# A change to a kernel

A Trainium2 kernel in raw Bass. Each change is traced through the code before it is run; then its result is given, and at the end why.

## The inputs

From the reference program:

~~~python
D_MODEL = 4096
BATCH = 1
SEQ = 256
DEPTH = 1
D_MIX = D_MODEL
W_CONV = D_MIX // 2
CONV_GROUPS = 16
CONV_K = 3
N_HEADS = 16
HEAD_DIM = (D_MIX - W_CONV) // N_HEADS
N_KV = 4
GQA = N_HEADS // N_KV
W_ATT = N_HEADS * HEAD_DIM
W_KV = N_KV * HEAD_DIM
L_CMP = 32
D_CMP = 16
L_SLC = 64
N_SEL = 16
N_LOCAL = 2
WIN = 512
Q_BLOCK = 128
SEL_Q_CHUNK = 32
N_BRANCH = 3
DEEPNORM_ALPHA = (2 * DEPTH) ** 0.25
DEEPNORM_BETA = (8 * DEPTH) ** -0.25
LN_EPS = 1e-5
NEG = -1e30
BIG = 1e9
SPLIT_SIZES = (W_CONV, W_CONV, W_CONV, W_CONV,
               W_ATT,
               W_KV, W_KV, W_KV, W_KV, W_KV, W_KV,
               W_ATT,
               N_HEADS * N_BRANCH)
N_IN = sum(SPLIT_SIZES)
kernel_name = "hymba_conv_nsa_deepnorm"
_drawn_inputs = setup_inputs
def setup_inputs(seed: int = 0) -> dict:
    key = jax.random.key(seed)
    ks = jax.random.split(key, 12)
    f32 = jnp.float32
    def nrm(k, shape, s):
        return jax.random.normal(k, shape, f32) * s
    return {
        "x": nrm(ks[0], (BATCH, SEQ, D_MODEL), 1.0),
        "w_in": nrm(ks[1], (DEPTH, D_MODEL, N_IN), D_MODEL ** -0.5),
        "conv_w": nrm(ks[2], (DEPTH, CONV_K, W_CONV), CONV_K ** -0.5),
        "cmp_pos_k": nrm(ks[3], (DEPTH, L_CMP, HEAD_DIM), 0.2),
        "cmp_w1_k": nrm(ks[4], (DEPTH, L_CMP * HEAD_DIM, HEAD_DIM), (L_CMP * HEAD_DIM) ** -0.5),
        "cmp_w2_k": nrm(ks[5], (DEPTH, HEAD_DIM, HEAD_DIM), HEAD_DIM ** -0.5),
        "cmp_pos_v": nrm(ks[6], (DEPTH, L_CMP, HEAD_DIM), 0.2),
        "cmp_w1_v": nrm(ks[7], (DEPTH, L_CMP * HEAD_DIM, HEAD_DIM), (L_CMP * HEAD_DIM) ** -0.5),
        "cmp_w2_v": nrm(ks[8], (DEPTH, HEAD_DIM, HEAD_DIM), HEAD_DIM ** -0.5),
        "w_out": nrm(ks[9], (DEPTH, D_MIX, D_MODEL), D_MIX ** -0.5 * DEEPNORM_BETA),
        "ln_g": 1.0 + nrm(ks[10], (DEPTH, D_MODEL), 0.02),
        "ln_b": nrm(ks[11], (DEPTH, D_MODEL), 0.02),
    }
def setup_inputs(seed=0):
    import zlib
    import numpy as np
    out = dict(_drawn_inputs(seed))
    spreads = {}
    factors = {'cmp_pos_k': 8.0,
     'cmp_w1_k': 5.151,
     'cmp_w2_k': 5.103,
     'cmp_pos_v': 5.001,
     'ln_g': 2.853,
     'ln_b': 2.87}
    for name, (base, spread) in spreads.items():
        noise = np.random.default_rng([zlib.crc32(name.encode()), seed]).standard_normal(out[name].shape)
        drawn = base * np.exp(spread * noise) if base else spread * noise
        out[name] = __import__('jax').numpy.asarray(drawn.astype(out[name].dtype))
    for name, factor in factors.items():
        out[name] = (out[name] * factor).astype(out[name].dtype)
    return out
~~~

## The kernel

This version passes the check below. Parts that the changes do not touch are left out, as marked.

~~~python
from contextlib import ExitStack
import numpy as np
import concourse.bass as bass
from concourse import mybir
F32 = mybir.dt.float32
F32R = mybir.dt.float32r
BF16 = mybir.dt.bfloat16
ALU = mybir.AluOpType
ACT = mybir.ActivationFunctionType
AX = mybir.AxisListType
P = 128
D = 4096
T = 256
TT = T // P
KT = D // P
W = 512
WC = 2048
HD = 128
NKV = 4
GQA = 4
WKV = NKV * HD
LC, DC = 32, 16
NC = T // DC - LC // DC + 1
SCALE = float(HD) ** -0.5
ALPHA = 2.0 ** 0.25
EPS = 1e-5
NEG = -1e30
C_H, C_BG, C_CG, C_ZC, C_Q = (WC * i for i in range(5))
C_KCMP = 5 * WC
C_VCMP = C_KCMP + WKV
C_KV = C_VCMP + WKV
C_ZA = C_KV + 4 * WKV
C_GATE = C_ZA + WC
NG = 48
GK = 2
GC = KT // GK
RING = 4
AHEAD = RING - 1
PRO = 2 * GC + 2 + 8
CH = 7
TURN = CH * GC
OUT0 = PRO + NKV * TURN
NOUT = D // W
LAST = OUT0 + NOUT * GC
assert TURN % RING == 0 and GC % RING == 0
ZA, KV, Q, H, CG, ZC, BG = range(CH)
PAIR = (1, 0, 1, 0, 1, 0, 2)
I_CMP, I_S, I_T, I_V, PERIOD = 54, 56, 60, 63, 10
I_U = CH * GC - 14
COLS = {ZA: C_ZA, Q: C_Q, H: C_H, CG: C_CG, ZC: C_ZC, BG: C_BG}
FW = 1024
FIN = T // P * D // FW
FIN_POOL = (1, 4)
FIN_DVE = tuple(i for i in range(FIN) if i not in FIN_POOL)
class Signal:
    def __init__(self, sem, per=0, before=0):
        self.sem, self.per, self.before = sem, per, before
    def at(self, g, k):
        return g * self.per + (self.before + k)
def chunk_done(g, c):
    return g * TURN + (PRO + GC * (c + 1))
def landed_at(n, g=0, per=TURN):
    first, twice = PRO + KV * GC, GC // RING
    if n >= OUT0:
        extra, again = NKV * twice, 0
    else:
        extra, again = min(max((n - first) // RING + 1, 0), twice), twice
    return g * (16 * (per // RING + again)) + 16 * (n // RING + 1 + extra)
def over_keys(m):
    return m[:, :, :].rearrange("p r (t a) -> p (r t) a", a=1).to_broadcast([P, GQA * TT, NC])
def build(nc, x, w_in, conv_w, pos_k, w1_k, w2_k, pos_v, w1_v, w2_v, w_out, ln_g, ln_b, out):
    x, out = x[0], out[0]
    w_in, conv_w, w_out = w_in[0], conv_w[0], w_out[0]
    pos, w1, w2 = (pos_k[0], pos_v[0]), (w1_k[0], w1_v[0]), (w2_k[0], w2_v[0])
    with ExitStack() as ctx:
        top = [(nc.sbuf_base + 31) // 32 * 32]
        def region(kib):
            at = top[0]
            top[0] += int(kib * 1024)
            return at
        def place(name, shape, dt, at):
            return nc.alloc_sbuf_tensor_at(name, shape, dt, offset=at)
        def own(name, shape, dt):
            size = int(np.prod(shape[1:])) * (2 if dt == BF16 else 4)
            return place(name, shape, dt, region((size + 31) // 32 * 32 / 1024))
        r_x = region(64)
        xt_hi = place("xt_hi", [P, KT, T], F32R, r_x)
        xt_lo = place("xt_lo", [P, KT, T], F32R, r_x + 32 * 1024)
# ... lines 89 to 91 left out
        r_m = region(64)
# ... lines 93 to 96 left out
        a_hi = place("a_hi", [P, 2, 2, NKV, T], F32R, r_m + 32 * 1024)
        a_lo = place("a_lo", [P, 2, 2, NKV, T], F32R, r_m + 48 * 1024)
        raw = [own(f"raw{i}", [P, GK * W], F32) for i in range(RING)]
        w_hi = [own(f"w_hi{i}", [P, GK * W], F32R) for i in range(RING)]
        w_lo = [own(f"w_lo{i}", [P, GK * W], F32R) for i in range(RING)]
        r_s = top[0]
# ... lines 103 to 105 left out
        q_t = own("q_t", [P, GQA, T], F32)
# ... lines 107 to 121 left out
        gates = own("gates", [P, TT, NG], F32)
        gates_g = own("gates_g", [P, TT, GQA * 3], F32)
        kc = own("kc", [P, NKV, NC], F32)
        kc_g = own("kc_g", [P, NC], F32)
# ... lines 126 to 139 left out
        conv_rows = place("conv_rows", [48, P], F32, r_s + 8 * 1024)
        pos_sb = place("pos_sb", [P, 2, 2, HD], F32, r_s + 9 * 1024)
        w2_sb = place("w2_sb", [P, 2, HD], F32, r_s + 11 * 1024)
        hid = place("hid", [P, 2, NC, NKV], F32, r_s + 12 * 1024)
# ... lines 144 to 150 left out
        bank = [ctx.enter_context(nc.psum_tensor(f"bank{i}", [P, W], F32)) for i in range(8)]
        def sem(name):
            return ctx.enter_context(nc.semaphore(name))
        landed = [sem(f"landed{i}") for i in range(RING)]
        s_hi = sem("s_hi")
        s_lo = sem("s_lo")
        s_used = sem("s_used")
        s_const = sem("s_const")
        s_pool = sem("s_pool")
        s_small = sem("s_small")
        x_in = [sem(f"x_in{i}") for i in range(4)]
        xt_ps, xt_h, xt_l = sem("xt_ps"), sem("xt_h"), sem("xt_l")
        taps_ps, taps_in = sem("taps_ps"), sem("taps_in")
        a_in = sem("a_in")
        a_ps, a_h, a_l = sem("a_ps"), sem("a_h"), sem("a_l")
        gates_in = sem("gates_in")
        hid_in = sem("hid_in")
        c_ps, c_in = sem("c_ps"), sem("c_in")
# ... lines 169 to 215 left out
        block = ctx.enter_context(nc.Block())
        def as_f32(ap):
            return ap.bitcast(F32)
        @block.sync
        def _(sp):
            def load(slot, src, shape):
                k, c = shape
                dst = raw[slot][:, 0:k * c].rearrange("p (k c) -> p k c", k=k)
                sp.dma_start(dst, src).then_inc(landed[slot], 16)
            def rows(w, r0, n, c0, width):
                return w[bass.ds(r0, n * P), bass.ds(c0, width)].rearrange("(k p) c -> p k c", p=P)
            n = 0
            for q in range(4):
                cols = slice(q * D // 4, (q + 1) * D // 4)
                sp.dma_start(x_tok[:, :, cols], x[:, cols].rearrange("(t p) c -> p t c", p=P)
                             ).then_inc(x_in[q], 16)
                if n < RING:
                    for _ in range(2):
                        load(n % RING, rows(w_in, n * GK * P, GK, C_KCMP, W), (GK, W))
                        n += 1
            for n in range(RING, 2 * GC):
                sp.wait_ge(s_lo, n - AHEAD)
                c0 = C_KCMP if n < GC else C_VCMP
                load(n % RING, rows(w_in, n % GC * GK * P, GK, c0, W), (GK, W))
            for j in range(2):
                n = 2 * GC + j
                sp.wait_ge(s_lo, n - AHEAD)
                load(n % RING, rows(w_in, j * 16 * P, 16, C_GATE, NG), (16, NG))
            for j in range(8):
                n = 2 * GC + 2 + j
                sp.wait_ge(s_lo, n - AHEAD)
                load(n % RING, rows(w1[j // 4], j % 4 * 8 * HD, 8, 0, HD), (8, HD))
# ... lines 248 to 281 left out
        def _(pool):
            pool.dma_start(conv_rows[:, :], conv_w.rearrange("k (b c) -> (k b) c", c=P)
                           ).then_inc(s_small, 16)
            for i in range(2):
                for a in range(P // DC):
                    pool.dma_start(pos_sb[a * DC:(a + 1) * DC, i],
                                   pos[i].rearrange("(h b) d -> b h d", h=2)).then_inc(s_small, 16)
                pool.dma_start(w2_sb[:, i], w2[i]).then_inc(s_small, 16)
            pool.memset(ident[:, :], 0.0).then_inc(s_pool, 1)
            pool.memset(causal[:, :], 0.0).then_inc(s_pool, 1)
            pool.memset(c_neg[:, :, :], 0.0).then_inc(s_pool, 1)
            pool.memset(c_ok[:, :, :], 1.0).then_inc(s_pool, 1)
            pool.wait_ge(s_pool, 4)
            pool.affine_select(out=ident[:, :], in_=ident[:, :], compare_op=ALU.not_equal, fill=1.0,
                               base=0, pattern=[[-1, P]], channel_multiplier=1).then_inc(s_const, 1)
            pool.affine_select(out=causal[:, :], in_=causal[:, :], compare_op=ALU.is_ge, fill=NEG,
                               base=0, pattern=[[-1, P]], channel_multiplier=1).then_inc(s_const, 1)
            for m, fill in ((c_neg, NEG), (c_ok, 0.0)):
                pool.affine_select(out=m[:, :, :], in_=m[:, :, :], compare_op=ALU.is_ge, fill=fill,
                                   base=-(LC - 1), pattern=[[P, TT], [-DC, NC]],
                                   channel_multiplier=1).then_inc(s_const, 1)
            pool.wait_ge(s_const, 4)
            pool.tensor_copy(ident_b[:, :], ident[:, :]).then_inc(s_const, 1)
            pool.wait_ge(c_in, 2)
            pool.wait_ge(gates_in, 2)
            pool.wait_ge(taps_in, 1)
            with pool.Fori(0, NKV) as g:
                pool.wait_ge(cv.sem, cv.at(g, 0))
                for dst, src in ((kc_g[:, :], kc[:, bass.ds(g, 1), :]),
                                 (vc_g[0:NC, :], vc[0:NC, bass.ds(g, 1), :])):
                    pool.tensor_copy(dst, src.rearrange("p a n -> p (a n)")).then_inc(group_in.sem, 1)
                pool.tensor_copy(taps_g[:, :, :], taps[:, :, bass.ds(g * 4, 4)]).then_inc(group_in.sem, 1)
                pool.tensor_copy(gates_g[:, :, :], gates[:, :, bass.ds(g * (3 * GQA), 3 * GQA)]
                                 ).then_inc(group_in.sem, 1)
            pool.wait_ge(s_used, OUT0)
            for dst, src in ((gamma, ln_g), (beta, ln_b)):
                pool.dma_start(dst[:, :], src.to_broadcast([P, D])).then_inc(norm_in, 16)
            with pool.Fori(0, NOUT // 2) as c2:
                for b in range(2):
                    pool.wait_ge(y_sum, c2 * 4 + (2 * b + 2))
                    pool.dma_start(x_res[b][:, :, :],
                                   x[:, bass.ds(c2 * (2 * W) + b * W, W)].rearrange(
                                       "(t p) c -> p t c", p=P)).then_inc(res_in[b], 16)
            for i in FIN_POOL:
                t, c0 = divmod(i * FW, D)
                pool.wait_ge(n_gamma, i + 1)
                v = y[:, t, c0:c0 + FW]
                pool.tensor_tensor(v, v, beta[:, c0:c0 + FW], ALU.add).then_inc(n_out_p, 1)
        @block.scalar
        def _(act):
            def split(n, g=0, per=TURN):
                s = n % RING
                act.wait_ge(landed[s], landed_at(n, g, per))
                if n >= RING:
                    act.wait_ge(s_used, g * per + (n - AHEAD))
                act.activation(w_hi[s][:, :], raw[s][:, :], ACT.Copy).then_inc(s_hi, 1)
            def split_small(n, width):
                s = n % RING
                act.wait_ge(landed[s], landed_at(n))
                act.wait_ge(s_used, n - AHEAD)
                act.activation(w_hi[s][:, 0:width], raw[s][:, 0:width], ACT.Copy).then_inc(s_hi, 1)
            def x_high(q):
                for b in range(4):
                    act.wait_ge(xt_ps, 4 * q + b + 1)
                    k = 8 * q + 2 * b
                    act.activation(xt_hi[:, k:k + 2, :], bank[4 + b][:, :].rearrange(
                        "p (k t) -> p k t", k=2), ACT.Copy).then_inc(xt_h, 1)
            def a_high(i):
                for b in range(4):
                    act.wait_ge(a_ps, 4 * i + b + 1)
                    h, g0 = b // 2, b % 2 * 2
                    act.activation(a_hi[:, i, h, g0:g0 + 2, :], bank[4 + b][:, :].rearrange(
                        "p (g t) -> p g t", g=2), ACT.Copy).then_inc(a_h, 1)
# ... lines 355 to 357 left out
            for i in range(2 * GC + 10):
                n = i + AHEAD
                if i < GC and i % 4 == 2 and i < GC - 2:
                    x_high(i // 4 + 1)
                if i == GC + 4:
                    a_high(0)
                if i == 2 * GC + 2:
                    for t in range(TT):
                        act.wait_ge(s_used, 2 * GC + 2)
                        act.activation(gates[:, t, :], bank[t][:, 0:NG], ACT.Sigmoid
                                       ).then_inc(gates_in, 1)
                    a_high(1)
                if n < 2 * GC:
                    split(n)
                elif n < 2 * GC + 2:
                    split_small(n, 16 * NG)
                elif n < PRO:
                    split_small(n, 8 * HD)
            for i in range(2):
                act.wait_ge(s_used, 2 * GC + 2 + 4 * (i + 1))
                act.activation(hid[:, i].rearrange("p n g -> p (n g)"), bank[2 + i][:, 0:NC * NKV],
                               ACT.Silu).then_inc(hid_in, 1)
            for n in range(PRO, PRO + AHEAD):
                split(n)
            def evacuate(dst, func, c, g, done):
                act.wait_ge(s_used, chunk_done(g, c))
                for t in range(TT):
                    act.activation(dst[:, t, :], bank[2 * PAIR[c] + t][:, :], func
                                   ).then_inc(done.sem, 1)
# ... lines 387 to 455 left out
        def _(dve):
            def split(n, g=0, per=TURN, width=GK * W):
                s = n % RING
                dve.wait_ge(s_hi, g * per + (n + 1))
                dve.tensor_tensor(w_lo[s][:, 0:width], raw[s][:, 0:width], as_f32(w_hi[s][:, 0:width]),
                                  ALU.subtract).then_inc(s_lo, 1)
            def low(dst, src, high, done):
                dve.tensor_tensor(dst, src, as_f32(high), ALU.subtract).then_inc(done, 1)
            def x_low(q):
                for b in range(4):
                    dve.wait_ge(xt_h, 4 * q + b + 1)
                    k = 8 * q + 2 * b
                    low(xt_lo[:, k:k + 2, :], bank[4 + b][:, :].rearrange("p (k t) -> p k t", k=2),
                        xt_hi[:, k:k + 2, :], xt_l)
            def a_low(i):
                for b in range(4):
                    dve.wait_ge(a_h, 4 * i + b + 1)
                    h, g0 = b // 2, b % 2 * 2
                    low(a_lo[:, i, h, g0:g0 + 2, :], bank[4 + b][:, :].rearrange("p (g t) -> p g t", g=2),
                        a_hi[:, i, h, g0:g0 + 2, :], a_l)
            def a_tokens(i):
                for t in range(TT):
                    dve.wait_ge(s_used, GC * (i + 1))
                    for h in range(2):
                        last = dve.tensor_tensor(
                            a_tok[:, i, h, t, :].rearrange("p (g d) -> p g d", g=NKV),
                            bank[2 * i + t][:, :].rearrange("p (g d) -> p g d", g=NKV),
                            pos_sb[:, i, h:h + 1, :].to_broadcast([P, NKV, HD]), ALU.add)
                        last.then_inc(a_in, 1)
# ... lines 485 to 490 left out
            for i in range(2 * GC + 10):
                n = i + AHEAD
                if i < GC and i % 4 == 2 and i < GC - 2:
                    x_low(i // 4 + 1)
# ... lines 495 to 497 left out
                if i == GC + 2:
                    dve.wait_ge(taps_ps, 1)
                    dve.tensor_copy(taps[:, :, :].rearrange("p k b -> p (k b)"), bank[6][:, 0:48]
                                    ).then_inc(taps_in, 1)
                if i == GC + 4:
                    a_low(0)
                if i == 2 * GC:
                    a_tokens(1)
                if i == 2 * GC + 2:
                    a_low(1)
                if n < 2 * GC:
                    split(n)
                elif n < 2 * GC + 2:
                    split(n, width=16 * NG)
                elif n < PRO:
                    split(n, width=8 * HD)
            dve.wait_ge(c_ps, 1)
            dve.tensor_copy(kc[:, :, :].rearrange("p g n -> p n g"),
                            bank[6][:, 0:NC * NKV].rearrange("p (n g) -> p n g", g=NKV)).then_inc(c_in, 1)
            dve.wait_ge(c_ps, 2)
            dve.tensor_copy(vc[0:NC, :, :], bank[7][0:NC, :].rearrange("p (g d) -> p g d", g=NKV)
                            ).then_inc(c_in, 1)
            for n in range(PRO, PRO + AHEAD):
                split(n)
            def gate(g):
                dve.wait_ge(s_used, chunk_done(g, -1))
                dve.wait_ge(zc_tok.sem, zc_tok.at(g, 0))
                for t in range(TT):
                    dve.tensor_tensor(tok_b[:, t, :], bank[4 + t][:, :], tok_b[:, t, :], ALU.mult
                                      ).then_inc(g_tok.sem, 1)
# ... lines 528 to 534 left out
            def conv_low(g, block0):
                for b in range(2):
                    dve.wait_ge(y_hi.sem, y_hi.at(g, b + 1))
                    at = bass.ds(block0 + 2 * b, 2)
                    low(mix_lo[:, at, :], conv[:, 2 * b:2 * b + 2, :], mix_hi[:, at, :], y_lo.sem)
# ... lines 540 to 696 left out
        def _(pe):
            def granule(s, hi, lo, k0, pair, width, tiles, first, last):
                for k in range(tiles):
                    wh = w_hi[s][:, k * width:(k + 1) * width]
                    wl = w_lo[s][:, k * width:(k + 1) * width]
                    for t in range(TT):
                        xh, xl = (m[:, k0 + k, t * P:(t + 1) * P] for m in (hi, lo))
                        acc = bank[2 * pair + t][:, 0:width]
                        pe.matmul(acc, xh, wl, start=first and k == 0, stop=False)
                        pe.matmul(acc, xh, wh, start=False, stop=False)
                        mm = pe.matmul(acc, xl, wh, start=False, stop=last and k == tiles - 1)
                mm.then_inc(s_used, 1)
            def transpose(dst, src):
                rows = src.shape[0]
                return pe.transpose(dst, src, ident[0:rows, 0:rows])
            def x_transposes(q):
                pe.wait_ge(x_in[q], 16)
                for b in range(4):
                    if q:
                        pe.wait_ge(xt_l, 4 * (q - 1) + b + 1)
                    for k in range(2):
                        kt = 8 * q + 2 * b + k
                        for t in range(TT):
                            last = transpose(bank[4 + b][:, k * T + t * P:k * T + (t + 1) * P],
                                             x_tok[:, t, kt * P:(kt + 1) * P])
                    last.then_inc(xt_ps, 1)
            def a_transposes(i):
                pe.wait_ge(a_in, 4 * i + 4)
                for b in range(4):
                    if i == 0:
                        pe.wait_ge(xt_l, 12 + b + 1)
                    else:
                        pe.wait_ge(a_l, b + 1)
                    h = b // 2
                    for gg in range(2):
                        g = b % 2 * 2 + gg
                        for t in range(TT):
                            last = transpose(bank[4 + b][:, gg * T + t * P:gg * T + (t + 1) * P],
                                             a_tok[:, i, h, t, g * HD:(g + 1) * HD])
                    last.then_inc(a_ps, 1)
            def chunk_granules(base, g, per, hi, lo, pair, steps):
                for j in range(GC):
                    steps(j)
                    n = base + j
                    pe.wait_ge(s_lo, g * per + (n + 1))
                    granule(n % RING, hi, lo, GK * j, pair, W, GK, j == 0, j == GC - 1)
            pe.wait_ge(s_const, 5)
            x_transposes(0)
            def chunk0_steps(j):
                if j % 4 == 2 and j < GC - 2:
                    x_transposes(j // 4 + 1)
                pe.wait_ge(xt_l, j + 1)
            def chunk1_steps(j):
                if j == 2:
                    pe.wait_ge(s_small, small)
                    pe.wait_ge(xt_l, 16)
                    transpose(bank[6][:, 0:48], conv_rows[:, :]).then_inc(taps_ps, 1)
                if j == 4:
                    pe.wait_ge(taps_in, 1)
                    a_transposes(0)
            chunk_granules(0, 0, 0, xt_hi, xt_lo, 0, chunk0_steps)
            chunk_granules(GC, 0, 0, xt_hi, xt_lo, 1, chunk1_steps)
            pe.wait_ge(a_in, 4)
            for j in range(2):
                n = 2 * GC + j
                pe.wait_ge(s_lo, n + 1)
                granule(n % RING, xt_hi, xt_lo, 16 * j, 0, NG, 16, j == 0, j == 1)
            a_transposes(1)
            pe.wait_ge(a_in, 8)
            for i in range(2):
                for j in range(4):
                    n = 2 * GC + 2 + 4 * i + j
                    pe.wait_ge(s_lo, n + 1)
                    pe.wait_ge(a_l, 4 * i + 4)
                    for k in range(8):
                        pos_in = 8 * j + k
                        h = pos_in // DC
                        tokens = slice(pos_in, pos_in + DC * (NC - 1) + 1, DC)
                        ah, al = (m[:, i, h, :, tokens].rearrange("p g n -> p n g") for m in (a_hi, a_lo))
                        wh, wl = (m[n % RING][:, k * HD:(k + 1) * HD] for m in (w_hi, w_lo))
                        acc = bank[2 + i][:, 0:NC * NKV].rearrange("p (n g) -> p n g", g=NKV)
                        pe.matmul(acc, wh, al, start=pos_in == 0, stop=False)
                        pe.matmul(acc, wh, ah, start=False, stop=False)
                        mm = pe.matmul(acc, wl, ah, start=False, stop=pos_in == LC - 1)
                    mm.then_inc(s_used, 1)
            pe.wait_ge(hid_in, 1)
            pe.wait_ge(a_l, 8)
            pe.matmul(bank[6][:, 0:NC * NKV], w2_sb[:, 0, :], hid[:, 0].rearrange("p n g -> p (n g)"),
                      start=True, stop=True).then_inc(c_ps, 1)
            pe.wait_ge(hid_in, 2)
            for g in range(NKV):
                mm = pe.matmul(bank[7][0:NC, g * HD:(g + 1) * HD], hid[:, 1, :, g], w2_sb[:, 1, :],
                               start=True, stop=True)
            mm.then_inc(c_ps, 1)
            def gate_transposes(g):
                pe.wait_ge(cv.sem, cv.at(g, 0))
                pe.wait_ge(g_tok.sem, g_tok.at(g, 2))
                for b in range(2):
                    for f in range(2):
                        for t in range(TT):
                            last = transpose(bank[6 + b][:, f * T + t * P:f * T + (t + 1) * P],
                                             tok_b[:, t, (2 * b + f) * P:(2 * b + f + 1) * P])
                    last.then_inc(g_ps.sem, 1)
            def heads_transposes(done):
                for b in range(2):
                    for f in range(2):
                        for t in range(TT):
                            last = transpose(bank[6 + b][:, f * T + t * P:f * T + (t + 1) * P],
                                             tok_a[:, t, (2 * b + f) * P:(2 * b + f + 1) * P])
                    last.then_inc(done.sem, 1)
            def group_steps(g, i):
                if i == 3:
                    gate_transposes(g)
                if i == GC * (ZA + 1) + 3:
# ... lines 811 to 825 left out
                if i == I_CMP:
                    pe.wait_ge(q_in.sem, q_in.at(g, 2))
                    pe.wait_ge(group_in.sem, group_in.at(g, 4))
                    for r in range(GQA):
                        for t in range(TT):
                            c0 = (r * TT + t) * 16
                            mm = pe.matmul(bank[7][:, c0:c0 + NC], q_t[:, r, t * P:(t + 1) * P], kc_g[:, :],
# ... lines 833 to 881 left out
            pe.wait_ge(c_in, 2)
            pe.wait_ge(gates_in, 2)
# ... lines 884 to 888 left out
            def out_steps(j):
                if j == 14:
                    pe.wait_ge(y_lo.sem, y_lo.at(NKV, 2))
# ... lines 892 to 895 left out
NAMES = ["x", "w_in", "conv_w", "cmp_pos_k", "cmp_w1_k", "cmp_w2_k", "cmp_pos_v", "cmp_w1_v",
         "cmp_w2_v", "w_out", "ln_g", "ln_b"]
def kernel(**inputs):
# ... lines 899 to 902 left out
    for name in NAMES:
        a = np.ascontiguousarray(inputs[name])
        arrays[f"in_{name}"] = a
        args.append(nc.dram_tensor(f"in_{name}", a.shape, mybir.dt.from_np(a.dtype),
                                   kind="ExternalInput").ap())
    o = nc.dram_tensor("out_y", (1, T, D), F32, kind="ExternalOutput").ap()
# ... lines 909 to 911 left out
~~~

## The check

Each version is built for the chip and then run in the instruction-level simulator with its race detector on. The run must end, and the outputs must be finite and agree with the reference within bounds. A version can fail by a data race, a semaphore race, a deadlock, NaN or inf, wrong values, a read of memory that it has not written, or a refusal by the build. The simulator fills memory that was never written with NaN and refuses most reads of bytes that still belong to an earlier tile.

## Change 1, to the kernel above

~~~diff
--- before.py
+++ after.py
@@ -36,7 +36,11 @@
 GC = KT // GK
 RING = 4
 AHEAD = RING - 1
-PRO = 2 * GC + 2 + 8
+MLP_K = GC + 10
+GATE0 = 2 * GC + 4
+MLP_V = GATE0 + 3
+PRO = GATE0 + 8
+XP = 8
 CH = 7
 TURN = CH * GC
 OUT0 = PRO + NKV * TURN
@@ -50,7 +54,7 @@
 COLS = {ZA: C_ZA, Q: C_Q, H: C_H, CG: C_CG, ZC: C_ZC, BG: C_BG}
 FW = 1024
 FIN = T // P * D // FW
-FIN_POOL = (1, 4)
+FIN_POOL = (0, 2, 4, 5)
 FIN_DVE = tuple(i for i in range(FIN) if i not in FIN_POOL)
 class Signal:
     def __init__(self, sem, per=0, before=0):
@@ -94,11 +98,10 @@
         mix_lo = place("mix_lo", [P, KT, T], F32R, r_m + 32 * 1024)
         x_tok = place("x_tok", [P, TT, D], F32, r_m)
         a_tok = place("a_tok", [P, 2, 2, TT, W], F32, r_m)
-        a_hi = place("a_hi", [P, 2, 2, NKV, T], F32R, r_m + 32 * 1024)
-        a_lo = place("a_lo", [P, 2, 2, NKV, T], F32R, r_m + 48 * 1024)
+        a_t = place("a_t", [P, 2, 2, 2, NKV, T], F32R, r_m + 32 * 1024)
         raw = [own(f"raw{i}", [P, GK * W], F32) for i in range(RING)]
-        w_hi = [own(f"w_hi{i}", [P, GK * W], F32R) for i in range(RING)]
-        w_lo = [own(f"w_lo{i}", [P, GK * W], F32R) for i in range(RING)]
+        parts = [own(f"parts{i}", [P, 2, GK * W], F32R) for i in range(RING)]
+        w_hi, w_lo = ([w[:, i, :] for w in parts] for i in range(2))
         r_s = top[0]
         tok_a = own("tok_a", [P, TT, W], F32)
         tok_b = own("tok_b", [P, TT, W], F32)
@@ -121,8 +124,8 @@
         taps_g = own("taps_g", [P, 3, 4], F32)
         gates = own("gates", [P, TT, NG], F32)
         gates_g = own("gates_g", [P, TT, GQA * 3], F32)
-        kc = own("kc", [P, NKV, NC], F32)
-        kc_g = own("kc_g", [P, NC], F32)
+        kc = own("kc", [P, NKV, DC], F32)
+        kc_g = own("kc_g", [P, DC], F32)
         vc = own("vc", [P, NKV, HD], F32)
         vc_g = own("vc_g", [P, HD], F32)
         sc = own("sc", [P, GQA, TT, NC], F32)
@@ -140,7 +143,10 @@
         conv_rows = place("conv_rows", [48, P], F32, r_s + 8 * 1024)
         pos_sb = place("pos_sb", [P, 2, 2, HD], F32, r_s + 9 * 1024)
         w2_sb = place("w2_sb", [P, 2, HD], F32, r_s + 11 * 1024)
-        hid = place("hid", [P, 2, NC, NKV], F32, r_s + 12 * 1024)
+        hid = place("hid", [P, 2, NKV, DC], F32, r_s + 12 * 1024)
+        hid_4 = place("hid_4", [P, 2, 2, HD], F32, r_s)
+        gate_t = place("gate_t", [P, T], F32, r_s + 2048)
+        fold = place("fold", [P, P // 2], F32, r_s + 3072)
         x_res = [place(f"x_res{i}", [P, TT, W], F32, r_s + 4096 * i) for i in range(2)]
         stats = place("stats", [P, TT, NOUT, 6], F32, r_s + 8192)
         mv = place("mv", [P, TT, 2], F32, r_s + 9 * 1024)
@@ -158,14 +164,15 @@
         s_const = sem("s_const")
         s_pool = sem("s_pool")
         s_small = sem("s_small")
-        x_in = [sem(f"x_in{i}") for i in range(4)]
+        x_in = [sem(f"x_in{i}") for i in range(XP)]
         xt_ps, xt_h, xt_l = sem("xt_ps"), sem("xt_h"), sem("xt_l")
         taps_ps, taps_in = sem("taps_ps"), sem("taps_in")
         a_in = sem("a_in")
         a_ps, a_h, a_l = sem("a_ps"), sem("a_h"), sem("a_l")
-        gates_in = sem("gates_in")
-        hid_in = sem("hid_in")
-        c_ps, c_in = sem("c_ps"), sem("c_in")
+        a_pad = sem("a_pad")
+        hid_4_in, hid_ps, hid_in = sem("hid_4_in"), sem("hid_ps"), sem("hid_in")
+        gate_t_in, gates_ps, gates_in = sem("gate_t_in"), sem("gates_ps"), sem("gates_in")
+        kc_ps, kc_in, vc_ps, vc_in = sem("kc_ps"), sem("kc_in"), sem("vc_ps"), sem("vc_in")
         group_in = Signal(sem("group_in"), 4)
         g_tok = Signal(sem("g_tok"), 2)
         g_ps = Signal(sem("g_ps"), 2)
@@ -216,6 +223,10 @@
         block = ctx.enter_context(nc.Block())
         def as_f32(ap):
             return ap.bitcast(F32)
+        def a_block(i, part, b):
+            h, g0 = b // 2, b % 2 * 2
+            src = bank[4 + b][:, :].rearrange("p (g t) -> p g t", g=2)
+            return a_t[:, i, h, part, g0:g0 + 2, 0:T - h * DC], src[:, :, h * DC:T]
         @block.sync
         def _(sp):
             def load(slot, src, shape):
@@ -224,27 +235,28 @@
                 sp.dma_start(dst, src).then_inc(landed[slot], 16)
             def rows(w, r0, n, c0, width):
                 return w[bass.ds(r0, n * P), bass.ds(c0, width)].rearrange("(k p) c -> p k c", p=P)
-            n = 0
-            for q in range(4):
-                cols = slice(q * D // 4, (q + 1) * D // 4)
+            def first_loads(n):
+                if n < GC:
+                    load(n % RING, rows(w_in, n * GK * P, GK, C_KCMP, W), (GK, W))
+                elif MLP_K <= n < MLP_K + 4:
+                    load(n % RING, rows(w1[0], (n - MLP_K) * 8 * HD, 8, 0, HD), (8, HD))
+                elif n < GATE0:
+                    j = n - GC - (4 if n >= MLP_K else 0)
+                    load(n % RING, rows(w_in, j * GK * P, GK, C_VCMP, W), (GK, W))
+                elif MLP_V <= n < MLP_V + 4:
+                    load(n % RING, rows(w1[1], (n - MLP_V) * 8 * HD, 8, 0, HD), (8, HD))
+                else:
+                    j = n - GATE0 - (4 if n >= MLP_V else 0)
+                    load(n % RING, rows(w_in, j * 8 * P, 8, C_GATE + NG - P, P), (8, P))
+            for q in range(XP):
+                cols = slice(q * D // XP, (q + 1) * D // XP)
                 sp.dma_start(x_tok[:, :, cols], x[:, cols].rearrange("(t p) c -> p t c", p=P)
                              ).then_inc(x_in[q], 16)
-                if n < RING:
-                    for _ in range(2):
-                        load(n % RING, rows(w_in, n * GK * P, GK, C_KCMP, W), (GK, W))
-                        n += 1
-            for n in range(RING, 2 * GC):
+                if q < RING:
+                    first_loads(q)
+            for n in range(RING, PRO):
                 sp.wait_ge(s_lo, n - AHEAD)
-                c0 = C_KCMP if n < GC else C_VCMP
-                load(n % RING, rows(w_in, n % GC * GK * P, GK, c0, W), (GK, W))
-            for j in range(2):
-                n = 2 * GC + j
-                sp.wait_ge(s_lo, n - AHEAD)
-                load(n % RING, rows(w_in, j * 16 * P, 16, C_GATE, NG), (16, NG))
-            for j in range(8):
-                n = 2 * GC + 2 + j
-                sp.wait_ge(s_lo, n - AHEAD)
-                load(n % RING, rows(w1[j // 4], j % 4 * 8 * HD, 8, 0, HD), (8, HD))
+                first_loads(n)
             with sp.Fori(0, NKV) as g:
                 for c in range(CH):
                     with sp.Fori(0, GC // RING) as j:
@@ -280,18 +292,12 @@
             sp.wait_ge(stored, 16 * FIN)
         @block.gpsimd
         def _(pool):
-            pool.dma_start(conv_rows[:, :], conv_w.rearrange("k (b c) -> (k b) c", c=P)
-                           ).then_inc(s_small, 16)
-            for i in range(2):
-                for a in range(P // DC):
-                    pool.dma_start(pos_sb[a * DC:(a + 1) * DC, i],
-                                   pos[i].rearrange("(h b) d -> b h d", h=2)).then_inc(s_small, 16)
-                pool.dma_start(w2_sb[:, i], w2[i]).then_inc(s_small, 16)
             pool.memset(ident[:, :], 0.0).then_inc(s_pool, 1)
             pool.memset(causal[:, :], 0.0).then_inc(s_pool, 1)
             pool.memset(c_neg[:, :, :], 0.0).then_inc(s_pool, 1)
             pool.memset(c_ok[:, :, :], 1.0).then_inc(s_pool, 1)
-            pool.wait_ge(s_pool, 4)
+            pool.memset(fold[:, :], 0.0).then_inc(s_pool, 1)
+            pool.wait_ge(s_pool, 5)
             pool.affine_select(out=ident[:, :], in_=ident[:, :], compare_op=ALU.not_equal, fill=1.0,
                                base=0, pattern=[[-1, P]], channel_multiplier=1).then_inc(s_const, 1)
             pool.affine_select(out=causal[:, :], in_=causal[:, :], compare_op=ALU.is_ge, fill=NEG,
@@ -302,8 +308,23 @@
                                    channel_multiplier=1).then_inc(s_const, 1)
             pool.wait_ge(s_const, 4)
             pool.tensor_copy(ident_b[:, :], ident[:, :]).then_inc(s_const, 1)
-            pool.wait_ge(c_in, 2)
-            pool.wait_ge(gates_in, 2)
+            for i in range(2):
+                for a in range(P // DC):
+                    pool.dma_start(pos_sb[a * DC:(a + 1) * DC, i],
+                                   pos[i].rearrange("(h b) d -> b h d", h=2)).then_inc(s_small, 16)
+                pool.dma_start(w2_sb[:, i], w2[i]).then_inc(s_small, 16)
+            pool.dma_start(conv_rows[:, :], conv_w.rearrange("k (b c) -> (k b) c", c=P)
+                           ).then_inc(s_small, 16)
+            for i in range(2):
+                for part in range(2):
+                    pool.memset(as_f32(a_t[:, i, 1, part, :, T - DC:T]), 0.0).then_inc(a_pad, 1)
+            for half in range(2):
+                f = fold[half * (P // 2):(half + 1) * (P // 2), :]
+                pool.affine_select(out=f, in_=f, compare_op=ALU.not_equal, fill=1.0, base=0,
+                                   pattern=[[-1, P // 2]], channel_multiplier=1).then_inc(s_const, 1)
+            pool.wait_ge(kc_in, 1)
+            pool.wait_ge(vc_in, 1)
+            pool.wait_ge(gates_in, 1)
             pool.wait_ge(taps_in, 1)
             with pool.Fori(0, NKV) as g:
                 pool.wait_ge(cv.sem, cv.at(g, 0))
@@ -335,50 +356,40 @@
                 if n >= RING:
                     act.wait_ge(s_used, g * per + (n - AHEAD))
                 act.activation(w_hi[s][:, :], raw[s][:, :], ACT.Copy).then_inc(s_hi, 1)
-            def split_small(n, width):
-                s = n % RING
-                act.wait_ge(landed[s], landed_at(n))
-                act.wait_ge(s_used, n - AHEAD)
-                act.activation(w_hi[s][:, 0:width], raw[s][:, 0:width], ACT.Copy).then_inc(s_hi, 1)
             def x_high(q):
-                for b in range(4):
-                    act.wait_ge(xt_ps, 4 * q + b + 1)
-                    k = 8 * q + 2 * b
-                    act.activation(xt_hi[:, k:k + 2, :], bank[4 + b][:, :].rearrange(
+                for b in range(2):
+                    act.wait_ge(xt_ps, 2 * q + b + 1)
+                    k = 4 * q + 2 * b
+                    act.activation(xt_hi[:, k:k + 2, :], bank[4 + q % 2 * 2 + b][:, :].rearrange(
                         "p (k t) -> p k t", k=2), ACT.Copy).then_inc(xt_h, 1)
             def a_high(i):
                 for b in range(4):
                     act.wait_ge(a_ps, 4 * i + b + 1)
-                    h, g0 = b // 2, b % 2 * 2
-                    act.activation(a_hi[:, i, h, g0:g0 + 2, :], bank[4 + b][:, :].rearrange(
-                        "p (g t) -> p g t", g=2), ACT.Copy).then_inc(a_h, 1)
+                    dst, src = a_block(i, 0, b)
+                    act.activation(dst, src, ACT.Copy).then_inc(a_h, 1)
             x_high(0)
             for n in range(AHEAD):
                 split(n)
-            for i in range(2 * GC + 10):
-                n = i + AHEAD
-                if i < GC and i % 4 == 2 and i < GC - 2:
-                    x_high(i // 4 + 1)
+            for i in range(PRO):
+                if i < GC - 2 and i % 2 == 0:
+                    x_high(i // 2 + 1)
                 if i == GC + 4:
                     a_high(0)
-                if i == 2 * GC + 2:
-                    for t in range(TT):
-                        act.wait_ge(s_used, 2 * GC + 2)
-                        act.activation(gates[:, t, :], bank[t][:, 0:NG], ACT.Sigmoid
-                                       ).then_inc(gates_in, 1)
+                if i == MLP_K + 6:
+                    act.wait_ge(hid_ps, 1)
+                    act.activation(hid[:, 0].rearrange("p g n -> p (g n)"), bank[1][:, 2 * HD:2 * HD + 64],
+                                   ACT.Silu).then_inc(hid_in, 1)
+                if i == GATE0 + 1:
                     a_high(1)
-                if n < 2 * GC:
-                    split(n)
-                elif n < 2 * GC + 2:
-                    split_small(n, 16 * NG)
-                elif n < PRO:
-                    split_small(n, 8 * HD)
-            for i in range(2):
-                act.wait_ge(s_used, 2 * GC + 2 + 4 * (i + 1))
-                act.activation(hid[:, i].rearrange("p n g -> p (n g)"), bank[2 + i][:, 0:NC * NKV],
-                               ACT.Silu).then_inc(hid_in, 1)
-            for n in range(PRO, PRO + AHEAD):
-                split(n)
+                split(i + AHEAD)
+            act.wait_ge(s_used, PRO)
+            act.activation(gate_t[:, :], bank[0][:, 0:T], ACT.Copy).then_inc(gate_t_in, 1)
+            act.wait_ge(hid_ps, 2)
+            act.activation(hid[:, 1].rearrange("p g n -> p (g n)"), bank[3][:, 0:64],
+                           ACT.Silu).then_inc(hid_in, 1)
+            act.wait_ge(gates_ps, 1)
+            act.activation(gates[:, :, :], bank[1][:, 0:T].rearrange("p (t c) -> p t c", t=TT)[:, :, P - NG:P],
+                           ACT.Sigmoid).then_inc(gates_in, 1)
             def evacuate(dst, func, c, g, done):
                 act.wait_ge(s_used, chunk_done(g, c))
                 for t in range(TT):
@@ -462,20 +473,19 @@
             def low(dst, src, high, done):
                 dve.tensor_tensor(dst, src, as_f32(high), ALU.subtract).then_inc(done, 1)
             def x_low(q):
-                for b in range(4):
-                    dve.wait_ge(xt_h, 4 * q + b + 1)
-                    k = 8 * q + 2 * b
-                    low(xt_lo[:, k:k + 2, :], bank[4 + b][:, :].rearrange("p (k t) -> p k t", k=2),
-                        xt_hi[:, k:k + 2, :], xt_l)
+                for b in range(2):
+                    dve.wait_ge(xt_h, 2 * q + b + 1)
+                    k = 4 * q + 2 * b
+                    low(xt_lo[:, k:k + 2, :], bank[4 + q % 2 * 2 + b][:, :].rearrange(
+                        "p (k t) -> p k t", k=2), xt_hi[:, k:k + 2, :], xt_l)
             def a_low(i):
                 for b in range(4):
                     dve.wait_ge(a_h, 4 * i + b + 1)
-                    h, g0 = b // 2, b % 2 * 2
-                    low(a_lo[:, i, h, g0:g0 + 2, :], bank[4 + b][:, :].rearrange("p (g t) -> p g t", g=2),
-                        a_hi[:, i, h, g0:g0 + 2, :], a_l)
+                    dst, src = a_block(i, 1, b)
+                    low(dst, src, a_block(i, 0, b)[0], a_l)
             def a_tokens(i):
                 for t in range(TT):
-                    dve.wait_ge(s_used, GC * (i + 1))
+                    dve.wait_ge(s_used, (GC, GATE0)[i])
                     for h in range(2):
                         last = dve.tensor_tensor(
                             a_tok[:, i, h, t, :].rearrange("p (g d) -> p g d", g=NKV),
@@ -488,37 +498,38 @@
             x_low(0)
             for n in range(AHEAD):
                 split(n)
-            for i in range(2 * GC + 10):
-                n = i + AHEAD
-                if i < GC and i % 4 == 2 and i < GC - 2:
-                    x_low(i // 4 + 1)
+            for i in range(PRO):
+                if i < GC - 2 and i % 2 == 0:
+                    x_low(i // 2 + 1)
                 if i == GC:
                     dve.wait_ge(s_small, small)
                     a_tokens(0)
-                if i == GC + 2:
+                if i == GC + 4:
+                    a_low(0)
+                if i == GC + 8:
                     dve.wait_ge(taps_ps, 1)
                     dve.tensor_copy(taps[:, :, :].rearrange("p k b -> p (k b)"), bank[6][:, 0:48]
                                     ).then_inc(taps_in, 1)
-                if i == GC + 4:
-                    a_low(0)
-                if i == 2 * GC:
+                if i == MLP_K + 4:
+                    dve.wait_ge(s_used, i)
+                    dve.tensor_copy(hid_4[:, 0].rearrange("p l e -> p (l e)"), bank[1][:, 0:2 * HD]
+                                    ).then_inc(hid_4_in, 1)
+                if i == MLP_K + 8:
+                    dve.wait_ge(kc_ps, 1)
+                    dve.tensor_copy(kc[:, :, :].rearrange("p g n -> p (g n)"), bank[1][:, 384:448]
+                                    ).then_inc(kc_in, 1)
+                if i == GATE0:
                     a_tokens(1)
-                if i == 2 * GC + 2:
+                if i == GATE0 + 1:
                     a_low(1)
-                if n < 2 * GC:
-                    split(n)
-                elif n < 2 * GC + 2:
-                    split(n, width=16 * NG)
-                elif n < PRO:
-                    split(n, width=8 * HD)
-            dve.wait_ge(c_ps, 1)
-            dve.tensor_copy(kc[:, :, :].rearrange("p g n -> p n g"),
-                            bank[6][:, 0:NC * NKV].rearrange("p (n g) -> p n g", g=NKV)).then_inc(c_in, 1)
-            dve.wait_ge(c_ps, 2)
+                if i == MLP_V + 4:
+                    dve.wait_ge(s_used, i)
+                    dve.tensor_copy(hid_4[:, 1].rearrange("p l e -> p (l e)"), bank[2][:, 0:2 * HD]
+                                    ).then_inc(hid_4_in, 1)
+                split(i + AHEAD)
+            dve.wait_ge(vc_ps, 1)
             dve.tensor_copy(vc[0:NC, :, :], bank[7][0:NC, :].rearrange("p (g d) -> p g d", g=NKV)
-                            ).then_inc(c_in, 1)
-            for n in range(PRO, PRO + AHEAD):
-                split(n)
+                            ).then_inc(vc_in, 1)
             def gate(g):
                 dve.wait_ge(s_used, chunk_done(g, -1))
                 dve.wait_ge(zc_tok.sem, zc_tok.at(g, 0))
@@ -711,22 +722,22 @@
                 return pe.transpose(dst, src, ident[0:rows, 0:rows])
             def x_transposes(q):
                 pe.wait_ge(x_in[q], 16)
-                for b in range(4):
-                    if q:
-                        pe.wait_ge(xt_l, 4 * (q - 1) + b + 1)
+                for b in range(2):
+                    if q >= 2:
+                        pe.wait_ge(xt_l, 2 * (q - 2) + b + 1)
                     for k in range(2):
-                        kt = 8 * q + 2 * b + k
+                        kt = 4 * q + 2 * b + k
                         for t in range(TT):
-                            last = transpose(bank[4 + b][:, k * T + t * P:k * T + (t + 1) * P],
+                            last = transpose(bank[4 + q % 2 * 2 + b][:, k * T + t * P:k * T + (t + 1) * P],
                                              x_tok[:, t, kt * P:(kt + 1) * P])
                     last.then_inc(xt_ps, 1)
             def a_transposes(i):
                 pe.wait_ge(a_in, 4 * i + 4)
                 for b in range(4):
                     if i == 0:
-                        pe.wait_ge(xt_l, 12 + b + 1)
+                        pe.wait_ge(xt_l, 2 * XP)
                     else:
-                        pe.wait_ge(a_l, b + 1)
+                        pe.wait_ge(taps_in, 1)
                     h = b // 2
                     for gg in range(2):
                         g = b % 2 * 2 + gg
@@ -738,56 +749,80 @@
                 for j in range(GC):
                     steps(j)
                     n = base + j
+                    if base == GC and n >= MLP_K:
+                        n += 4
                     pe.wait_ge(s_lo, g * per + (n + 1))
                     granule(n % RING, hi, lo, GK * j, pair, W, GK, j == 0, j == GC - 1)
             pe.wait_ge(s_const, 5)
             x_transposes(0)
             def chunk0_steps(j):
-                if j % 4 == 2 and j < GC - 2:
-                    x_transposes(j // 4 + 1)
+                if j < GC - 2 and j % 2 == 0:
+                    x_transposes(j // 2 + 1)
                 pe.wait_ge(xt_l, j + 1)
+            def mlp(i, j, acc):
+                n = (MLP_K, MLP_V)[i] + j
+                pe.wait_ge(s_lo, n + 1)
+                pe.wait_ge(a_l, 4 * i + 4)
+                for k in range(8):
+                    h, at = divmod(8 * j + k, DC)
+                    tokens = a_t[:, i, h].rearrange("p l g t -> p l (g t)")[:, :, at:NKV * T:DC]
+                    mm = pe.matmul(acc.rearrange("p (l e) -> p l e", l=2), tokens,
+                                   parts[n % RING][:, :, k * HD:(k + 1) * HD],
+                                   start=j == 0 and k == 0, stop=j == 3 and k == 7)
+                mm.then_inc(s_used, 1)
+            def sum_parts(i, acc):
+                pe.wait_ge(hid_4_in, i + 1)
+                pe.matmul(acc, hid_4[:, i, 0, :], fold[:, :], start=True, stop=False)
+                pe.matmul(acc, hid_4[:, i, 1, :], fold[:, :], start=False, stop=True).then_inc(hid_ps, 1)
             def chunk1_steps(j):
-                if j == 2:
+                i = GC + j + (4 if j >= MLP_K - GC else 0)
+                if i == GC + 4:
+                    a_transposes(0)
+                if i == GC + 8:
                     pe.wait_ge(s_small, small)
-                    pe.wait_ge(xt_l, 16)
+                    pe.wait_ge(a_l, 4)
                     transpose(bank[6][:, 0:48], conv_rows[:, :]).then_inc(taps_ps, 1)
-                if j == 4:
-                    pe.wait_ge(taps_in, 1)
-                    a_transposes(0)
+                if i == MLP_K + 4:
+                    pe.wait_ge(a_pad, 4)
+                    for m in range(4):
+                        mlp(0, m, bank[1][:, 0:2 * HD])
+                if i == MLP_K + 6:
+                    pe.wait_ge(s_const, 7)
+                    sum_parts(0, bank[1][:, 2 * HD:2 * HD + 64])
+                if i == MLP_K + 8:
+                    pe.wait_ge(hid_in, 1)
+                    pe.matmul(bank[1][:, 384:448], w2_sb[:, 0, :], hid[:, 0].rearrange("p g n -> p (g n)"),
+                              start=True, stop=True).then_inc(kc_ps, 1)
+            def gate_granule(n):
+                pe.wait_ge(s_lo, n + 1)
+                j = n - GATE0 - (4 if n >= MLP_V else 0)
+                for k in range(8):
+                    wh, wl = (m[n % RING][:, k * P:(k + 1) * P] for m in (w_hi, w_lo))
+                    xh, xl = (m[:, 8 * j + k, :] for m in (xt_hi, xt_lo))
+                    acc = bank[0][:, 0:T]
+                    pe.matmul(acc, wh, xl, start=j == 0 and k == 0, stop=False)
+                    pe.matmul(acc, wh, xh, start=False, stop=False)
+                    mm = pe.matmul(acc, wl, xh, start=False, stop=j == 3 and k == 7)
+                mm.then_inc(s_used, 1)
             chunk_granules(0, 0, 0, xt_hi, xt_lo, 0, chunk0_steps)
             chunk_granules(GC, 0, 0, xt_hi, xt_lo, 1, chunk1_steps)
-            pe.wait_ge(a_in, 4)
-            for j in range(2):
-                n = 2 * GC + j
-                pe.wait_ge(s_lo, n + 1)
-                granule(n % RING, xt_hi, xt_lo, 16 * j, 0, NG, 16, j == 0, j == 1)
+            gate_granule(GATE0)
             a_transposes(1)
-            pe.wait_ge(a_in, 8)
-            for i in range(2):
-                for j in range(4):
-                    n = 2 * GC + 2 + 4 * i + j
-                    pe.wait_ge(s_lo, n + 1)
-                    pe.wait_ge(a_l, 4 * i + 4)
-                    for k in range(8):
-                        pos_in = 8 * j + k
-                        h = pos_in // DC
-                        tokens = slice(pos_in, pos_in + DC * (NC - 1) + 1, DC)
-                        ah, al = (m[:, i, h, :, tokens].rearrange("p g n -> p n g") for m in (a_hi, a_lo))
-                        wh, wl = (m[n % RING][:, k * HD:(k + 1) * HD] for m in (w_hi, w_lo))
-                        acc = bank[2 + i][:, 0:NC * NKV].rearrange("p (n g) -> p n g", g=NKV)
-                        pe.matmul(acc, wh, al, start=pos_in == 0, stop=False)
-                        pe.matmul(acc, wh, ah, start=False, stop=False)
-                        mm = pe.matmul(acc, wl, ah, start=False, stop=pos_in == LC - 1)
-                    mm.then_inc(s_used, 1)
-            pe.wait_ge(hid_in, 1)
-            pe.wait_ge(a_l, 8)
-            pe.matmul(bank[6][:, 0:NC * NKV], w2_sb[:, 0, :], hid[:, 0].rearrange("p n g -> p (n g)"),
-                      start=True, stop=True).then_inc(c_ps, 1)
+            gate_granule(GATE0 + 1)
+            gate_granule(GATE0 + 2)
+            for m in range(4):
+                mlp(1, m, bank[2][:, 0:2 * HD])
+            gate_granule(MLP_V + 4)
+            sum_parts(1, bank[3][:, 0:64])
+            pe.wait_ge(gate_t_in, 1)
+            for t in range(TT):
+                last = transpose(bank[1][:, t * P:(t + 1) * P], gate_t[:, t * P:(t + 1) * P])
+            last.then_inc(gates_ps, 1)
             pe.wait_ge(hid_in, 2)
             for g in range(NKV):
-                mm = pe.matmul(bank[7][0:NC, g * HD:(g + 1) * HD], hid[:, 1, :, g], w2_sb[:, 1, :],
+                mm = pe.matmul(bank[7][0:NC, g * HD:(g + 1) * HD], hid[:, 1, g, 0:NC], w2_sb[:, 1, :],
                                start=True, stop=True)
-            mm.then_inc(c_ps, 1)
+            mm.then_inc(vc_ps, 1)
             def gate_transposes(g):
                 pe.wait_ge(cv.sem, cv.at(g, 0))
                 pe.wait_ge(g_tok.sem, g_tok.at(g, 2))
@@ -807,6 +842,8 @@
             def group_steps(g, i):
                 if i == 3:
                     gate_transposes(g)
+                if i == GC * KV:
+                    pe.wait_ge(gates_in, 1)
                 if i == GC * (ZA + 1) + 3:
                     pe.wait_ge(za_tok.sem, za_tok.at(g, 2))
                     pe.wait_ge(y_in.sem, y_in.at(g, 2))
@@ -829,7 +866,7 @@
                     for r in range(GQA):
                         for t in range(TT):
                             c0 = (r * TT + t) * 16
-                            mm = pe.matmul(bank[7][:, c0:c0 + NC], q_t[:, r, t * P:(t + 1) * P], kc_g[:, :],
+                            mm = pe.matmul(bank[7][:, c0:c0 + NC], q_t[:, r, t * P:(t + 1) * P], kc_g[:, 0:NC],
                                            start=True, stop=True)
                     mm.then_inc(sc_ps.sem, 1)
                 for r in range(GQA):
@@ -879,8 +916,7 @@
                     pe.wait_ge(u_tok.sem, u_tok.at(g, 2))
                     pe.wait_ge(o_in.sem, o_in.at(g, GQA))
                     heads_transposes(u_ps)
-            pe.wait_ge(c_in, 2)
-            pe.wait_ge(gates_in, 2)
+            pe.wait_ge(vc_in, 1)
             with pe.Fori(0, NKV) as g:
                 for c in range(CH):
                     chunk_granules(PRO + c * GC, g, TURN, xt_hi, xt_lo, PAIR[c],
~~~

### Trace

1. Hunks in order.
- Constants: `MLP_K`=26, `GATE0`=36, `MLP_V`=39, `PRO`=44 (was 42), `XP`=8. `FIN_POOL` has 4 entries.
- `a_t` replaces `a_hi`/`a_lo`; `parts` holds `w_hi`/`w_lo`; `kc`, `kc_g`, `hid` are 16 wide; `hid_4`, `gate_t`, `fold` are new at `r_s`.
- New semaphores; `a_block` shifts h=1 by 16 tokens.
- SP: `first_loads`, x in 8 pieces.
- Pool: `fold`, pad memsets, DMAs moved later, new waits.
- ACT and DVE: x in two banks per piece; prologue re-timed.
- PE: `mlp`, `sum_parts`, `gate_granule`; final waits become `vc_in` and `gates_in`.

2. Layout. `a_t` is 2·2·2·4·256·4 = 32768 bytes at `r_m`+32 KiB, past the 32 KiB `x_tok`. `hid_4` takes `r_s`+0..2047, `gate_t` 2048..3071, `fold` 3072..3327, all inside `tok_a`. `hid` is 512 bytes at +12 KiB. `kc` and `kc_g` round to 256 and 64 bytes as before, so the total is unchanged.

3. Ring numbering. Do loader and PE agree? Loads: 0..15 K columns; 16..25 V tiles 0..9; 26..29 `w1[0]`; 30..35 V tiles 10..15; 36..38 gate j=0..2; 39..42 `w1[1]`; 43 gate j=3. PE: chunk 1 at j=10 has i=30, runs `mlp` for n=26..29, then granule n=26+4=30. The tail runs 36, 37, 38, 39..42, 43. `s_used` ends at 44 = `PRO`. Every load fills 1024 columns, matching the full-width `split`. Gate columns end at `C_GATE`+48, the last column of `w_in`.

4. `PRO % RING` goes from 2 to 0. In `landed_at`, `(n - first) // RING + 1` counts from `first` whatever its residue. The SP main loop is left out.

5. x pieces. q=0 uses banks 4,5, q=1 banks 6,7, and q=2 returns to 4,5 behind `xt_l` 1, 2, the reads of q=0. q=7 is issued at j=12 and waits for `xt_l` 11, 12. Granule j needs k-tiles 2j, 2j+1, the (j+1)-th increment, and waits `xt_l, j + 1`. ACT's `x_high` at i needs PE step j=i, which needs `s_lo` ≥ i; splits up to i+2 precede it. No cycle forms.

6. `a_tok` overwrites `x_tok` after `s_used` 16; the last x transpose was issued at j=12. The Trainium skill, "PSUM — Partial Sum Buffer", states that matmuls start and complete in program order, so those reads are finished. `a_transposes(0)` waits `a_in` 4 and `xt_l` 16. The taps transpose into bank 6 at i=24 waits `a_l, 4`. `a_transposes(1)` waits `taps_in, 1`, with `a_l` 4 already seen by PE.

7. Pad. Is any byte read by `tokens` unwritten? For h=1 ACT and DVE write tokens 0..239; `at:NKV*T:DC` with n=15 reaches 240+at. Pool's four memsets cover 240..255 for both i and both parts, disjoint from those writes, and `pe.wait_ge(a_pad, 4)` precedes the first `mlp`. For h=1, slot at+16n holds token 16+at+16n with position 16+at, the same element the old slice read. The memset writes a float32r tensor through an fp32 view; the Trainium skill does not say whether the build accepts that, and this stays open.

8. `mlp` shapes. The stationary operand is [128, 2, 64], 128 columns, step 16 within the partition. The moving operand is [128, 2, 128], the output 256 fp32 in one bank. Output partition is l·64+g·16+n. `sum_parts` contracts with `fold`, 1 where partition mod 64 equals the column, giving [e, (g n)], the layout of `hid`. Should the second half count partitions from 0 rather than 64, that half stays zero and only the low-part terms of the activations drop out. `fold` is zeroed under `s_pool` 5 and read after `s_const` 7.

9. `s_const` now goes to 7 while PE waits for 5. Could a `fold` increment stand in for `ident_b`? The Trainium skill, "GPSIMD Engine Reference", says an instruction completes when all eight cores are done, and each core takes instructions in turn. The `ident_b` copy spans all 128 partitions and comes first, so increment 5 is its own.

10. Bank 1. `a_tokens(0)` reads it; `a_in` 4 was waited at i=20. `mlp(0)` writes 0..255; DVE copies after `s_used` 30; `sum_parts` writes 256..319 after `hid_4_in` 1; ACT reads after `hid_ps` 1; the `w2` matmul writes 384..447 after `hid_in` 1 (with `s_small` waited at i=24); DVE copies after `kc_ps`. Each `start=True` follows a closed group. The gate transposes then overwrite bank 1, and PE never waits on `kc_in`. Is the `kc` copy unordered against them? They write columns 0..255, but the bank is the same. PE has waited `hid_4_in` 2, raised by a DVE instruction at i=43, nine steps after the copy at i=34 on the same strict-FIFO queue, with DVE's own waits between them. This is the weakest ordering in the change.

11. Tail. Bank 0 accumulates granules 36..38 and 43 with one start, and nothing else writes it. `mlp(1)` into bank 2 and `sum_parts(1)` into bank 3 follow `a_in` 8. Progress: granule 36 needs `s_lo` 37, and DVE has split 38 before `a_tokens(1)` waits `s_used` 36. `a_high(1)` and `a_low(1)` sit at i=37 after split 39; `mlp(1)` needs `a_l` 8 and splits 39..42, issued at i=36..39 behind `s_used` 36..39. DVE at i=43 waits `s_used` 43. ACT's order `gate_t`, `hid`, `gates` matches PE's `sum_parts`, `gate_t_in`, `hid_in` 2. The bank 7 matmuls follow `a_l` 8.

12. Gates. Bank 0 holds [column, token]; after the transpose, `P - NG:P` selects the 48 gate columns. All 128 partitions of `gate_t` are written before the read.

13. Removed waits `c_in` and `gates_in, 2`. ZA uses banks 2,3, freed by `hid_4_in` 2 and `hid_in` 2. KV uses banks 0,1, freed by `gate_t_in` and the new `gates_in` wait at i=16. `gate_transposes` into banks 6,7 follows `vc_in`. Pool waits `kc_in`, `vc_in`, `gates_in`, `taps_in`, each incremented once. Evacuations wait `s_used` at a chunk end, after PE's last reads of `hid_4`, `gate_t` and `fold`. Whether anything writes `tok_a` earlier lies in lines left out.

14. `FIN_POOL`: Pool still waits `n_gamma, i + 1`; the consumers of `n_out_p` are left out.

15. Weighing. No printed line shows a certain fault. The open risks, in order of meeting, are a build refusal of the pad memset or the strided float32r stationary operand, then a race report on bank 1. The riskiest access is the gate transposes into bank 1 after the `kc` copy, closed by `pe.wait_ge(hid_4_in, i + 1)` in `sum_parts(1)`. The forecast is that the version passes.

Verdict before the run: it passes the check (chance of passing: 66 in 100).

### Result

The version failed with a data race.

~~~text
RaceCondition: Serialization hazard (Pool instruction with Q7 core 4 reading SBUF partitions 64-79 then Pool instruction with Q7 core 0 reading SBUF partitions 64-79): the earlier instruction is Pool instruction #15 and engine Pool is only synchronized with Pool instructions through #14 when the current instruction issues; two Q7 cores both reading, or both writing, the same 16 SBUF partitions at the same time can corrupt data and hang the Pool engine (seen on trn2 hardware). Make the Pool engine wait for the earlier instruction's completion before it issues the current one.
Earlier instruction:
I-893 :  PL TensorCopy wait:S[s_const]>=4 out=[dt.bfloat16@ident_b_79_set:[[128, 128], [1, 128]]] in=[dt.float32@ident_78_set:[[128, 128], [1, 128]]]  update:S[s_const]++1
Current instruction:
I-920 :  PL TensorScalarAffineSelect out=[dt.float32@fold_108_set+4096:[[64, 64], [1, 64]]] in=[R[Pool_val_1065353216_921], dt.float32@fold_108_set+4096:[[64, 64], [1, 64]]] base=0 pattern=[[-1, 64]] channel_multiplier=1 compare_op=AluOpType.not_equal fill_value=nan  update:S[s_const]++1
~~~

## Trying a fix

The earlier instruction, Pool #15, is the 128-partition copy into `ident_b`; Pool is synchronized only through #14 when the `fold` select issues. Offset 4096 is row 64 times 64 elements, so this is `half` 1. Q7 cores count from the operand's start partition: the copy gives partitions 64-79 to core 4, the slice gives them to core 0, and nothing waits on increment 5. Change 1's `f = fold[half * (P // 2)...]` set it off. The four `a_pad` memsets, also 128 partitions wide and unwaited, carry the same hazard as writers. A repair must keep one core per partition block or wait for all these instructions. Full-height selects, with `base` 0 and -64, cure both at the source; their shared bytes then need a wait between them.

~~~diff
--- before.py
+++ after.py
@@ -320,7 +320,8 @@
                     pool.memset(as_f32(a_t[:, i, 1, part, :, T - DC:T]), 0.0).then_inc(a_pad, 1)
             for half in range(2):
-                f = fold[half * (P // 2):(half + 1) * (P // 2), :]
-                pool.affine_select(out=f, in_=f, compare_op=ALU.not_equal, fill=1.0, base=0,
-                                   pattern=[[-1, P // 2]], channel_multiplier=1).then_inc(s_const, 1)
+                pool.wait_ge(s_const, 5 + half)
+                pool.affine_select(out=fold[:, :], in_=fold[:, :], compare_op=ALU.not_equal, fill=1.0,
+                                   base=-half * (P // 2), pattern=[[-1, P // 2]],
+                                   channel_multiplier=1).then_inc(s_const, 1)
             pool.wait_ge(kc_in, 1)
             pool.wait_ge(vc_in, 1)
~~~

Every Pool compute operand here now starts at partition 0, so partitions 64-79 stay with core 4 in the copy, the memsets and both selects. Waits for 5 and 6 are met by earlier Pool increments, order increments 6 and 7 after PE's count of 5, and protect the in-place second select. Ones land at p = i and p = 64 + i; the total stays 7. The remaining risk is a hidden fault, chiefly bank 1 or left-out lines, so passing is likely but not certain. Chance of passing: 80 in 100.

The patched version passed the check.

The run confirms that the full-height selects with their waits clear the report; the patched version was not run on a chip. The patch cures the fault and gives up Pool's freedom to start the `fold` selects before the copy completes. "Nothing waits on increment 5" holds for Pool alone: PE has `pe.wait_ge(s_const, 5)`. Waits on `s_const` 5 and `a_pad` 4 before half-height selects would be another place, not run.

## Why change 1 failed

The rule comes from the message: two Q7 cores must not both read, or both write, the same 16 partitions at once, even in different tensors. Consecutive Pool instructions are no barrier between the cores.

Before the change every Pool compute operand started at partition 0, and Pool's next waits came, through PE, after `s_const` 5. The message reports corruption and hangs on trn2.

The trace in hindsight. Step 9 stood at both instructions and asked only which increment PE would see: "each core takes instructions in turn". It did not ask whether a core serves the same partitions in every instruction, and it never asked what Pool itself waits on. The printed code showed both: the `fold` half is the only Pool compute operand that starts above partition 0, and no `pool.wait_ge` stands between the `ident_b` copy and it.

Step 8 is reversed: "Should the second half count partitions from 0 rather than 64, that half stays zero". With `base=0`, counting from 0 gives the diagonal, and counting from 64 leaves zeros. The patched version no longer depends on which it is.

Step 15's "No printed line shows a certain fault" is false: the `ident_b` copy and the `fold` select, both printed, show it. The accesses that it ranked as risks (pad memset, strided operand, bank 1 after the `kc` copy) all stand in the patched version, and neither a build refusal nor a race report came.

To carry over. When a change adds a Pool compute instruction, or drops a wait between two, compare the start partitions of its operands with those of the earlier Pool compute instructions, in any tensor. Where two reads or two writes give the same 16 partitions to different Q7 cores, check that Pool has waited, directly or through another engine, for the earlier instruction's completion.
